# Transformer decoder block with two attention branches and a gated FFN

A Trainium2 kernel in Tile, and a series of changes to it. Each change is traced through the code, then its result is given.

The kernel computes one decoder block for 256 tokens of width 1024: RMS norm, two eight-head attention branches, sigmoid branch gates, an output projection and a convolution-gated FFN. The weight matrices other than `wf` stream in as 2048-column chunks through the three `raw` slots. `load` splits each 1024-column half into a float32r high part on ScalarE and a remainder on VectorE, held in the six `whi` and six `wlo` slots. `use(c, h)` loads five halves ahead and pops one pair. Each product with a streamed weight then takes three matmuls (high by high, high by low, low by high) into one of eight PSUM banks. Tile derives the semaphores and the slot reuse from the tiles that each instruction reads and writes, and TensorE keeps the written order through `manual_schedule`.

## The inputs

The reference program's inputs, by name, type and shape:

~~~text
x: float32 [1, 256, 1024]
attn_norm_g: float32 [1, 1024]
w_in: float32 [1, 1024, 5128]
b_forget: float32 [1, 8]
b_gate: float32 [1, 2, 1024]
moba_q_norm_g: float32 [1, 64]
moba_k_norm_g: float32 [1, 64]
fox_q_norm_g: float32 [1, 64]
fox_k_norm_g: float32 [1, 64]
w_branch_moba: float32 [1, 512, 1024]
w_branch_fox: float32 [1, 512, 1024]
w_out: float32 [1, 1024, 1024]
ffn_norm_g: float32 [1, 1024]
w_ffn_up: float32 [1, 1024, 5632]
ffn_conv_w: float32 [1, 3, 2816]
ffn_conv_b: float32 [1, 2816]
w_ffn_down: float32 [1, 2816, 1024]
~~~

## The kernel

This version passes the check below.

~~~python
from contextlib import ExitStack
import numpy as np
import concourse.bass as bass
import concourse.tile as tile
from concourse import mybir
from concourse._compat import with_exitstack
F32 = mybir.dt.float32
F32R = mybir.dt.float32r
BF16 = mybir.dt.bfloat16
AF = mybir.ActivationFunctionType
ALU = mybir.AluOpType
AX = mybir.AxisListType
PSUM = bass.MemoryType.PSUM
DRAM = bass.MemoryType.DRAM
P = 128
S = 256
NT = 2
D = 1024
KT = D // P
HD = 64
NH = 8
W4 = 512
DFF = 2816
NF = DFF // P
EPS = 1e-6
BIG = 1e30
HALF = 8
RB, HB, AHEAD = 3, 6, 5
NWARM = 9
GAPS = (128, 192)
XCUT = {0: [slice(0, 1)], 1: [slice(1, 2)], 2: [slice(2, 4)], 4: [slice(4, 6)], 6: [slice(6, 8)]}
C_G2, C_BG, C_CW, C_CB, C_QG, C_BF, C_GR = 0, 8, 24, 90, 112, 116, 124
C_END = 156
@with_exitstack
def decoder_block(ctx, tc, a, out):
    nc = tc.nc
    sb = ctx.enter_context(tc.tile_pool(name="sb", bufs=1))
    ps = ctx.enter_context(tc.tile_pool(name="ps", bufs=1, space=PSUM))
    dr = ctx.enter_context(tc.tile_pool(name="dr", bufs=1, space=DRAM))
    ctx.enter_context(tc.manual_schedule(engines={mybir.EngineType.PE}))
    def T(shape, tag, bufs=1, dt=F32):
        return sb.tile(shape, dt, tag=tag, bufs=bufs, name=tag)
    def bank():
        return ps.tile([P, 512], F32, tag="bank", bufs=8, name="bank")
    def gap(tag, n):
        nc.gpsimd.memset(T([P, n // 4], tag), 0.0)
    gap("gap0", GAPS[0])
    for tag in ("whi", "wlo"):
        T([P, 1024], tag, HB, F32R)
    gap("gap1", GAPS[1])
    for tag in ("xh", "xl", "oh", "ol"):
        T([P, KT, S], tag, 1, F32R)
    for tag in ("qT", "kT", "aT"):
        T([P, 4, S], tag, 1, F32R)
    nc.scalar.preload_act_table_set("natural_log_exp_and_others")
    chunks = [("qkv", m, h) for m in range(6) for h in range(2)]
    chunks += [("wg", c) for c in range(KT)]
    chunks += [("wb", c) for c in range(4)]
    chunks += [("wo", c) for c in range(4)]
    for j in range(NF // 2):
        chunks += [("wu", 2 * j), ("wu", 2 * j + 1)]
        if j > 0:
            chunks.append(("wd", j - 1))
    chunks.append(("wd", NF // 2 - 1))
    pos = {c: i for i, c in enumerate(chunks)}
    split = {}
    state = {"next": 0, "raw": None}
    def load(upto):
        while state["next"] <= min(upto, 2 * len(chunks) - 1):
            i, h = divmod(state["next"], 2)
            c = chunks[i]
            n = 2 if i < 2 else 1
            if h == 0:
                w = 512 if i < 2 else 1024 if i == 2 else 2048
                src = a[c[0]]
                for j in c[1:]:
                    src = src[j]
                raw = state["raw"] = T([P, 2048], "raw", RB)
                for j in range(2048 // w):
                    if i < 2:
                        for k in XCUT.get(4 * i + j, ()):
                            load_x(k)
                    nc.sync.dma_start(raw[:, j * w:(j + 1) * w], src[:, j * w:(j + 1) * w])
            raw = state["raw"][:, h * 1024:(h + 1) * 1024]
            hi = T([P, 1024], "whi", HB, F32R)
            lo = T([P, 1024], "wlo", HB, F32R)
            w = 1024 // n
            for j in range(n):
                s = slice(j * w, (j + 1) * w)
                if i < 2:
                    split_x(2 * (2 * i + h) + j)
                nc.scalar.activation(hi[:, s], raw[:, s], AF.Copy)
                nc.vector.tensor_tensor(lo[:, s], raw[:, s], hi[:, s].bitcast(F32), op=ALU.subtract)
            split[c, h] = (hi, lo)
            state["next"] += 1
    def use(c, h):
        load(2 * pos[c] + h + AHEAD)
        return split.pop((c, h))
    def use4(c, h):
        return [w.rearrange("p (k m i) -> p k m i", k=4, i=2) for w in use(c, h)]
    sm = T([P, C_END], "sm")
    g1 = T([P, KT], "g1")
    nc.scalar.dma_start(g1, a["g1"])
    def col(c, n=1):
        return sm[:, c:c + n]
    xT = T([P, KT, S], "xT")
    xh = T([P, KT, S], "xh", 1, F32R)
    xl = T([P, KT, S], "xl", 1, F32R)
    def load_x(k):
        nc.sync.dma_start(xT[:, k], a["xT"][:, k])
    def split_x(k):
        g = g1[:, k:k + 1]
        if k == 0:
            nc.vector.tensor_scalar_mul(xh[:, k], xT[:, k], g)
        else:
            nc.scalar.activation(xh[:, k], xT[:, k], AF.Copy, scale=g)
        nc.vector.scalar_tensor_tensor(xl[:, k], xT[:, k], g, xh[:, k].bitcast(F32), op0=ALU.mult, op1=ALU.subtract)
    warm = T([P, 512], "sq", 2, BF16)
    nc.vector.memset(warm, 0.0)
    wp = bank()
    for j in range(NWARM):
        nc.tensor.matmul(wp, warm[:, 0:P], warm, start=True, stop=True)
    load(3)
    nc.sync.dma_start(sm, a["smalls"])
    ones1 = T([P, 1], "ones1")
    nc.vector.memset(ones1, 1.0)
    xsq = []
    for j in range(2):
        q = T([P, 4, S], "qn", 2)
        xsq.append(q)
        nc.scalar.activation(q, xT[:, 4 * j:4 * j + 4], AF.Square)
    xss = T([P, 3, 512], "bias")
    nc.gpsimd.tensor_tensor(xss[:, 0], xsq[0][:, 0:2].rearrange("p k t -> p (k t)"), xsq[0][:, 2:4].rearrange("p k t -> p (k t)"), op=ALU.add)
    nc.gpsimd.tensor_tensor(xss[:, 1], xsq[1][:, 0:2].rearrange("p k t -> p (k t)"), xsq[1][:, 2:4].rearrange("p k t -> p (k t)"), op=ALU.add)
    nc.gpsimd.tensor_tensor(xss[:, 2], xss[:, 0], xss[:, 1], op=ALU.add)
    nc.gpsimd.tensor_tensor(xss[:, 0, 0:S], xss[:, 2, 0:S], xss[:, 2, S:2 * S], op=ALU.add)
    load(7)
    cst = T([P, 840], "cst")
    nc.sync.dma_start(cst, a["consts"])
    ident = cst[:, 0:128]
    tri = cst[:, 128:256]
    ones = cst[:, 256:384]
    mask3 = cst[:, 384:768]
    cos2 = cst[:, 768:832].rearrange("p (t c) -> p t c", t=NT)
    sel = cst[:, 832:840]
    wfr = T([P, KT, NH], "wfr")
    nc.sync.dma_start(wfr, a["wf"])
    def rsqrt_mean(dst, ss, n, shape, tag, bufs=2):
        w = T([P, 3] + shape, tag, bufs)
        v, y, t = w[:, 0], w[:, 1], w[:, 2]
        nc.vector.tensor_scalar(v, ss, 1.0 / n, EPS, op0=ALU.mult, op1=ALU.add)
        nc.scalar.activation(t, v, AF.Ln)
        nc.scalar.activation(y, t, AF.Exp, scale=-0.5)
        nc.vector.scalar_tensor_tensor(t, v, -0.5, y, op0=ALU.mult, op1=ALU.mult)
        nc.vector.tensor_tensor(t, t, y, op=ALU.mult)
        nc.vector.scalar_tensor_tensor(dst, t, 1.5, y, op0=ALU.add, op1=ALU.mult)
    rs = T([P, NT], "rs")
    rope = []
    def norm1():
        ssp = bank()
        for t in range(NT):
            nc.tensor.matmul(ssp[:, t:t + 1], xss[:, 0, t * P:(t + 1) * P], ones1, start=True, stop=True)
        rsqrt_mean(rs, ssp[:, 0:NT], D, [NT], "rsv")
        for i in range(2):
            gr = sm[:, C_GR + 16 * i:C_GR + 16 * (i + 1)][:, None, :].to_broadcast([P, NT, 16])
            rc = T([P, NT, 16], f"rc{i}")
            rsn = T([P, NT, 16], f"rsn{i}")
            nc.vector.tensor_tensor(rc, cos2[:, :, 0:16], gr, op=ALU.mult)
            nc.vector.tensor_tensor(rsn, cos2[:, :, 16:32], gr, op=ALU.mult)
            rope.append((rc, rsn))
    V = T([P, NT, 2 * W4], "V")
    def project(m, pt, h):
        for hh in range(2):
            wh, wl = use(("qkv", m, h), hh)
            for k2 in range(2):
                k = 4 * h + 2 * hh + k2
                rh, rl = wh[:, k2 * 512:(k2 + 1) * 512], wl[:, k2 * 512:(k2 + 1) * 512]
                for i, (lhs, rhs) in enumerate(((xh, rh), (xh, rl), (xl, rh))):
                    for t in range(NT):
                        nc.tensor.matmul(pt[t], lhs[:, k, t * P:(t + 1) * P], rhs, start=(k == 0 and i == 0), stop=(k == KT - 1 and i == 2))
    def finish_v(pt, m):
        for t in range(NT):
            nc.scalar.activation(V[:, t, m * W4:(m + 1) * W4], pt[t], AF.Copy, scale=rs[:, t:t + 1])
    def finish_qk(pt, br, isk):
        qn = T([P, NT, NH, HD], "qn", 2)
        ss = T([P, NT, NH], "ss", 2)
        for t in range(NT):
            sq = T([P, W4], "sq", 2)
            nc.scalar.activation(sq, pt[t], AF.Square, scale=rs[:, t:t + 1])
            nc.vector.tensor_reduce(ss[:, t], sq.rearrange("p (h d) -> p h d", h=NH), axis=AX.X, op=ALU.add)
        f = T([P, NT, NH], "qf", 2)
        rsqrt_mean(f.rearrange("p t h -> p (t h)"), ss.rearrange("p t h -> p (t h)"), HD, [NT * NH], "qfv")
        for t in range(NT):
            nc.vector.tensor_scalar(f[:, t], f[:, t], rs[:, t:t + 1], 1.0 if isk else -HD ** -0.5, op0=ALU.mult, op1=ALU.mult)
            nc.vector.tensor_tensor(qn[:, t], pt[t].rearrange("p (h d) -> p h d", h=NH),
                                    f[:, t, :, None].to_broadcast([P, NH, HD]), op=ALU.mult)
        if br == 0:
            rc, rsn = rope[isk]
            p1 = T([P, NT, NH, 16], "p1", 1)
            p2 = T([P, NT, NH, 16], "p2", 1)
            x16 = qn[:, :, :, 0:16]
            nc.vector.tensor_tensor(p1, x16, rc[:, :, None, :].to_broadcast([P, NT, NH, 16]), op=ALU.mult)
            nc.vector.tensor_tensor(p2, x16, rsn[:, :, None, :].to_broadcast([P, NT, NH, 16]), op=ALU.mult)
            nc.vector.tensor_tensor(qn[:, :, :, 0:8], p1[:, :, :, 0:8], p2[:, :, :, 8:16], op=ALU.add)
            nc.vector.tensor_tensor(qn[:, :, :, 8:16], p1[:, :, :, 8:16], p2[:, :, :, 0:8], op=ALU.add)
        return qn
    qT = T([P, 4, S], "qT")
    kT = T([P, 4, S], "kT")
    halves = (slice(0, HD), slice(HD, P))
    def turn_qk(qn, br, isk):
        g = col(C_QG + 2 * br + isk)
        tp = banks()
        for t in range(NT):
            for b in range(4):
                for h, r in enumerate(halves):
                    src = qn[r, t, 2 * b:2 * b + 2].rearrange("p h d -> p (h d)")
                    nc.tensor.transpose(tp[h][:, (4 * t + b) * HD:(4 * t + b + 1) * HD], src, ident[r, r])
        dst = (kT if isk else qT).rearrange("p b (t h c) -> p h t b c", t=NT, h=2)
        for h in range(2):
            src = tp[h].rearrange("p (t b c) -> p t b c", t=NT, b=4)
            if h == 0:
                nc.scalar.activation(dst[:, h], src, AF.Copy, scale=g)
            else:
                nc.vector.tensor_scalar_mul(dst[:, h], src, g)
    bias = T([P, NH, 384], "bias")
    cc = T([P, NT, NH], "cc")
    fg = {}
    def forget_a():
        wfg = T([P, KT, 32], "wfg")
        nc.gpsimd.memset(wfg, 0.0)
        nc.vector.tensor_tensor(wfg[:, :, 0:NH], wfr, g1[:, :, None].to_broadcast([P, KT, NH]), op=ALU.mult)
        fp = bank()
        for k in range(KT):
            r = slice(32 * (k % 4), 32 * (k % 4 + 1))
            nc.tensor.matmul(fp[r, :S], wfg[:, k], xT[:, k], start=(k < 4), stop=(k >= 4))
        fs = T([P, 2, 384], "pT", 4)[:, 0, 0:S]
        nc.vector.tensor_copy(fs, fp[:, :S])
        fg["fs"] = fs
    def forget_b():
        fs = fg["fs"]
        ft = bank()
        for t in range(NT):
            nc.tensor.matmul(ft[:, t * NH:(t + 1) * NH], fs[:, t * P:(t + 1) * P], sel, start=True, stop=True)
        z = T([P, NT, NH], "z")
        for t in range(NT):
            nc.vector.scalar_tensor_tensor(z[:, t], ft[:, t * NH:(t + 1) * NH], rs[:, t:t + 1], col(C_BF, NH), op0=ALU.mult, op1=ALU.add)
        az = T([P, NT, NH], "az")
        nc.scalar.activation(az, z, AF.Abs)
        e = T([P, NT, NH], "ez")
        nc.scalar.activation(e, az, AF.Exp, scale=-1.0)
        u = T([P, NT, NH], "uz")
        nc.vector.tensor_scalar_add(u, e, 1.0)
        l = T([P, NT, NH], "lz")
        nc.scalar.activation(l, u, AF.Ln)
        d = T([P, NT, NH], "dz")
        nc.vector.scalar_tensor_tensor(d, u, -1.0, e, op0=ALU.add, op1=ALU.subtract)
        r = T([P, NT, NH], "rz")
        nc.vector.reciprocal(r, u)
        nc.vector.tensor_tensor(d, d, r, op=ALU.mult)
        nc.vector.tensor_tensor(l, l, d, op=ALU.subtract)
        lf = T([P, NT, NH], "lf")
        nc.vector.scalar_tensor_tensor(lf, z, 0.0, l, op0=ALU.min, op1=ALU.subtract)
        fg["lf"] = lf
    def forget_c():
        lf = fg["lf"]
        cp = bank()
        nc.tensor.matmul(cp[:, 0:8], tri, lf[:, 0], start=True, stop=True)
        nc.tensor.matmul(cp[:, 8:16], ones, lf[:, 0], start=True, stop=False)
        nc.tensor.matmul(cp[:, 8:16], tri, lf[:, 1], start=False, stop=True)
        nc.vector.tensor_copy(cc, cp[:, 0:16].rearrange("p (t h) -> p t h", t=NT))
    def forget_d():
        ctp = bank()
        for t in range(NT):
            nc.tensor.transpose(ctp[:8, t * P:(t + 1) * P], cc[:, t], ident)
        cT = T([P, 2, 384], "pT", 4)[:NH, 0, 0:S]
        nc.vector.tensor_copy(cT, ctp[:8, :S])
        cd = dr.tile([NH, S], F32, name="cd")
        nc.scalar.dma_start(cd, cT)
        cB = T([P, NH, S], "raw", RB)
        nc.scalar.dma_start(cB, bass.AP(tensor=cd.tensor, offset=cd.offset, ap=[[0, P], [S, NH], [1, S]]))
        fg["cB"] = cB
    def forget_bias():
        for j, (kb, t) in enumerate([(0, 0), (0, 1), (1, 1)]):
            dst = bias[:, :, j * P:(j + 1) * P]
            nc.vector.tensor_tensor(dst, fg["cB"][:, :, kb * P:(kb + 1) * P], cc[:, t, :, None].to_broadcast([P, NH, P]), op=ALU.subtract)
            if j != 1:
                nc.vector.tensor_tensor(dst, dst, mask3[:, None, 0:128].to_broadcast([P, NH, P]), op=ALU.add)
    oh = T([P, KT, S], "oh", 1, F32R)
    ol = T([P, KT, S], "ol", 1, F32R)
    probs = {}
    last_exp = []
    def scores(br, pairs):
        sps = [banks() for _ in pairs]
        for t in range(NT):
            ts, us = slice(t * P, (t + 1) * P), slice(0, (t + 1) * P)
            for pair, sp in zip(pairs, sps):
                for j, r in enumerate(halves):
                    nc.tensor.matmul(sp[j][:, t * P:t * P + (t + 1) * P], qT[r, pair, ts], kT[r, pair, us], start=True, stop=True)
        for pair, sp in zip(pairs, sps):
            softmax(br, pair, sp)
    def softmax(br, pair, sps):
        s = T([P, 2, 384], "s", 4)
        nm = T([P, 2, 2], "nm", 4)
        l = T([P, 2, 2], "l", 4)
        for j in range(2):
            h = 2 * pair + j
            sp = sps[j]
            for i, c in enumerate((slice(0, 128), slice(128, 384))):
                nc.vector.tensor_tensor_reduce(s[:, j, c], sp[:, c], mask3[:, c] if br == 0 else bias[:, h, c],
                                               scale=1.0, scalar=3e38, op0=ALU.add, op1=ALU.min, accum_out=nm[:, j, i:i + 1])
            for i, c in enumerate((slice(0, 128), slice(128, 384))):
                last_exp[:] = [nc.scalar.activation(s[:, j, c], s[:, j, c], AF.Exp, scale=-1.0, bias=nm[:, j, i:i + 1], accum_out=l[:, j, i:i + 1])]
        r = T([P, 2, 2], "r", 4)
        nc.vector.reciprocal(r, l)
        for j in range(2):
            for i, c in enumerate((slice(0, 128), slice(128, 384))):
                nc.vector.tensor_scalar_mul(s[:, j, c], s[:, j, c], r[:, j, i:i + 1])
        probs[br, pair] = s
    def turn(br, pair):
        s = probs.pop((br, pair))
        pT = T([P, 2, 384], "pT", 4)
        tp = banks()
        for j in range(2):
            for b in range(3):
                for h, r in enumerate(halves):
                    nc.tensor.transpose(tp[h][:, (3 * j + b) * HD:(3 * j + b + 1) * HD], s[r, j, b * P:(b + 1) * P], ident[r, r])
        dst = pT.rearrange("p j (b h c) -> p h j b c", b=3, h=2)
        for h in range(2):
            nc.scalar.activation(dst[:, h], tp[h][:, 0:384].rearrange("p (j b c) -> p j b c", j=2, b=3), AF.Copy)
        probs[br, pair] = pT
    def values(br):
        for pp in range(2):
            op = bank()
            for i, c in enumerate((slice(0, 256), slice(256, 384))):
                for q in range(2):
                    pair = 2 * pp + q
                    for j, r in enumerate(halves):
                        vc = br * W4 + (2 * pair + j) * HD
                        nc.tensor.matmul(op[r, q * S + i * P:(q + 1) * S], V[:, i, vc:vc + HD], probs[br, pair][:, j, c],
                                         start=(i == 0 and q == 0), stop=(i == 1 and q == 1))
            b = slice(4 * br + 2 * pp, 4 * br + 2 * pp + 2)
            o2 = op.rearrange("p (b t) -> p b t", b=2)
            nc.scalar.activation(oh[:, b], o2, AF.Copy)
            nc.vector.tensor_tensor(ol[:, b], o2, oh[:, b].bitcast(F32), op=ALU.subtract)
    gates = T([P, KT, 2, S], "gates")
    rsB = T([P, S], "rsB")
    def rs_row():
        rp = bank()
        for t in range(NT):
            nc.tensor.matmul(rp[:, t * P:(t + 1) * P], rs[:, t:t + 1].to_broadcast([P, P]), ident, start=True, stop=True)
        nc.vector.tensor_copy(rsB, rp[:, 0:S])
    def twin(kind, c, dst, mh, ml):
        for h in range(2):
            wh, wl = use4((kind, c), h)
            for i in range(2):
                o = dst[:, i * S:(i + 1) * S]
                for k4 in range(4):
                    k = 4 * h + k4
                    nc.tensor.matmul(o, wh[:, k4, :, i], mh[:, k], start=(k == 0 and i == 0), stop=False)
                    nc.tensor.matmul(o, wh[:, k4, :, i], ml[:, k], start=False, stop=False)
                    nc.tensor.matmul(o, wl[:, k4, :, i], mh[:, k], start=False, stop=(k == KT - 1 and i == 1))
    def gate(c):
        gp = bank()
        twin("wg", c, gp, xh, xl)
        nc.vector.tensor_tensor(gates[:, c], gp.rearrange("p (b t) -> p b t", b=2), rsB[:, None, :].to_broadcast([P, 2, S]), op=ALU.mult)
    def gate_sigmoid(c):
        for br in range(2):
            i = nc.scalar.activation(gates[:, c, br], gates[:, c, br], AF.Sigmoid, bias=col(C_BG + br * KT + c))
            after(i, last_exp[0])
    def after(i, j):
        tc.add_manual_dep(i.ins, j.ins.name, mybir.DependencyInfo(mybir.DependencyClass.NoSync, mybir.DependencyReason.DATA), reason="order")
    def banks():
        return [bank() for _ in range(NT)]
    pq, pk, pv = banks(), banks(), banks()
    project(0, pq, 0)
    project(0, pq, 1)
    project(1, pk, 0)
    norm1()
    rs_row()
    forget_a()
    qn = finish_qk(pq, 0, 0)
    project(1, pk, 1)
    kn = finish_qk(pk, 0, 1)
    project(2, pv, 0)
    forget_b()
    turn_qk(qn, 0, 0)
    project(2, pv, 1)
    turn_qk(kn, 0, 1)
    finish_v(pv, 0)
    pq, pk, pv = banks(), banks(), banks()
    project(3, pq, 0)
    forget_c()
    scores(0, (0, 1))
    project(3, pq, 1)
    qn = finish_qk(pq, 1, 0)
    forget_d()
    scores(0, (2, 3))
    project(4, pk, 0)
    turn(0, 0)
    turn(0, 1)
    project(4, pk, 1)
    kn = finish_qk(pk, 1, 1)
    turn(0, 2)
    turn(0, 3)
    turn_qk(qn, 1, 0)
    project(5, pv, 0)
    forget_bias()
    values(0)
    project(5, pv, 1)
    turn_qk(kn, 1, 1)
    finish_v(pv, 1)
    gate(0)
    scores(1, (0, 1))
    gate(1)
    scores(1, (2, 3))
    gate(2)
    gate(3)
    turn(1, 0)
    turn(1, 1)
    gate(4)
    turn(1, 2)
    turn(1, 3)
    gate(5)
    values(1)
    gate(6)
    gate(7)
    for c in range(KT):
        gate_sigmoid(c)
    mh = T([P, KT, S], "xh", 1, F32R)
    ml = T([P, KT, S], "xl", 1, F32R)
    for c in range(4):
        bp = banks()
        for br in range(2):
            wh, wl = use4(("wb", c), br)
            for j in range(2):
                o = bp[j][:, br * S:(br + 1) * S]
                for k in range(4):
                    nc.tensor.matmul(o, wh[:, k, :, j], oh[:, 4 * br + k], start=(k == 0), stop=False)
                    nc.tensor.matmul(o, wh[:, k, :, j], ol[:, 4 * br + k], start=False, stop=False)
                    nc.tensor.matmul(o, wl[:, k, :, j], oh[:, 4 * br + k], start=False, stop=(k == 3))
        for j in range(2):
            b = 2 * c + j
            m2 = T([P, 2, S], "sq", 2)
            nc.vector.tensor_tensor(m2, bp[j].rearrange("p (b t) -> p b t", b=2), gates[:, b], op=ALU.mult)
            nc.vector.tensor_tensor(m2[:, 0], m2[:, 0], m2[:, 1], op=ALU.add)
            nc.scalar.activation(mh[:, b], m2[:, 0], AF.Copy)
            nc.vector.tensor_tensor(ml[:, b], m2[:, 0], mh[:, b].bitcast(F32), op=ALU.subtract)
    hh = T([P, KT, S], "oh", 1, F32R)
    hl = T([P, KT, S], "ol", 1, F32R)
    acc = [bank() for _ in range(4)]
    x1 = xT
    sqs = T([P, S], "sqs")
    for c in range(4):
        for h in range(2):
            wh, wl = use4(("wo", c), h)
            j = 2 * (c % 2) + h
            for i in range(2):
                o = acc[j][:, i * S:(i + 1) * S]
                for k4 in range(4):
                    k = 4 * (c // 2) + k4
                    nc.tensor.matmul(o, wh[:, k4, :, i], mh[:, k], start=(k == 0 and i == 0), stop=False)
                    nc.tensor.matmul(o, wh[:, k4, :, i], ml[:, k], start=False, stop=False)
                    nc.tensor.matmul(o, wl[:, k4, :, i], mh[:, k], start=False, stop=(k == KT - 1 and i == 1))
            if c >= 2:
                xx = x1[:, 2 * j:2 * j + 2]
                nc.vector.tensor_tensor(xx, acc[j].rearrange("p (b t) -> p b t", b=2), xx, op=ALU.add)
                for b in (2 * j, 2 * j + 1):
                    g = col(C_G2 + b)
                    nc.scalar.activation(hh[:, b], x1[:, b], AF.Copy, scale=g)
                    nc.vector.scalar_tensor_tensor(hl[:, b], x1[:, b], g, hh[:, b].bitcast(F32), op0=ALU.mult, op1=ALU.subtract)
                sq = T([P, 2, S], "sq", 2)
                nc.scalar.activation(sq, xx, AF.Square)
                if j == 0:
                    nc.gpsimd.tensor_tensor(sqs, sq[:, 0], sq[:, 1], op=ALU.add)
                else:
                    nc.gpsimd.tensor_tensor(sqs, sqs, sq[:, 0], op=ALU.add)
                    nc.gpsimd.tensor_tensor(sqs, sqs, sq[:, 1], op=ALU.add)
    sp = bank()
    rs2 = T([P, S], "rs2")
    acts = {}
    def up(f):
        up_ = bank()
        twin("wu", f, up_, hh, hl)
        if f == 0:
            nc.tensor.matmul(sp[:, 0:S], ones, sqs, start=True, stop=True)
            rsqrt_mean(rs2, sp[:, 0:S], D, [S], "pT", 4)
        ev = T([P, 2, S], "sq", 2)
        nc.vector.tensor_tensor(ev, up_.rearrange("p (b t) -> p b t", b=2), rs2[:, None, :].to_broadcast([P, 2, S]), op=ALU.mult)
        u, g = ev[:, 0], ev[:, 1]
        w = T([P, 3, S], "s", 4)
        cv, sl, av = w[:, 0], w[:, 1], w[:, 2]
        nc.scalar.activation(cv, g, AF.Identity, scale=col(C_CW + 2 * NF + f), bias=col(C_CB + f))
        nc.vector.scalar_tensor_tensor(cv[:, 1:], g[:, 0:S - 1], col(C_CW + NF + f), cv[:, 1:], op0=ALU.mult, op1=ALU.add)
        nc.vector.scalar_tensor_tensor(cv[:, 2:], g[:, 0:S - 2], col(C_CW + f), cv[:, 2:], op0=ALU.mult, op1=ALU.add)
        nc.scalar.activation(sl, cv, AF.Silu)
        nc.vector.tensor_tensor(av, u, sl, op=ALU.mult)
        if f % 2 == 0:
            acts[f // 2] = T([P, 4, S], ("qT", "kT", "aT")[f // 2 % 3], 1, F32R)
        ah, al = acts[f // 2][:, f % 2], acts[f // 2][:, 2 + f % 2]
        nc.scalar.activation(ah, av, AF.Copy)
        nc.vector.tensor_tensor(al, av, ah.bitcast(F32), op=ALU.subtract)
    acc = [bank() for _ in range(5)]
    yy = T([P, KT, S], "gates")
    def down(p):
        ac = acts.pop(p)
        last = p == NF // 2 - 1
        w2 = [use4(("wd", p), h) for h in range(2)]
        order = [(h, d) for d in ((0, 1), (2, 3), (4, 5), (6,), (7,)) for h in range(2)] if last else [(h, (d,)) for h in range(2) for d in range(KT)]
        for h, ds in order:
            wh, wl = w2[h]
            ah, al = ac[:, h], ac[:, 2 + h]
            for d in ds:
                b = 4 if d == 7 else d // 2
                c = d % 2 if d < 6 else 0
                o = acc[b][:, c * S:(c + 1) * S]
                e, i = divmod(d, 2)
                nc.tensor.matmul(o, wh[:, e, :, i], ah, start=(p == 0 and h == 0 and c == 0), stop=False)
                nc.tensor.matmul(o, wh[:, e, :, i], al, start=False, stop=False)
                nc.tensor.matmul(o, wl[:, e, :, i], ah, start=False, stop=(last and h == 1 and d == ds[-1]))
            if last and h == 1:
                n = len(ds)
                y = yy[:, ds[0]:ds[0] + n]
                nc.vector.tensor_tensor(y, acc[b][:, 0:n * S].rearrange("p (b t) -> p b t", b=n), x1[:, ds[0]:ds[0] + n], op=ALU.add)
                nc.sync.dma_start(out[:, ds[0]:ds[0] + n], y)
    for j in range(NF // 2):
        up(2 * j)
        up(2 * j + 1)
        if j > 0:
            down(j - 1)
    down(NF // 2 - 1)
def _layout(i):
    f = np.float32
    x = i["x"][0]
    w = i["w_in"][0]
    k128 = lambda m: m.reshape(-1, P, m.shape[1]).transpose(1, 0, 2)
    c = np.ascontiguousarray
    a = {"xT": c(k128(x.T))}
    qkv = w[:, :6 * W4].reshape(2, 4, P, 6, W4)
    a["qkv"] = c(qkv.transpose(3, 0, 2, 1, 4).reshape(6, 2, P, 2048))
    a["wf"] = c(k128(w[:, 6 * W4:6 * W4 + NH]))
    wg = w[:, 6 * W4 + NH:].reshape(KT, P, 2, KT, P)
    a["wg"] = c(wg.transpose(3, 1, 0, 4, 2).reshape(KT, P, 2048))
    wb = np.concatenate([i["w_branch_moba"][0], i["w_branch_fox"][0]]).reshape(KT, P, 4, 2, P)
    a["wb"] = c(wb.transpose(2, 1, 0, 4, 3).reshape(4, P, 2048))
    wo = i["w_out"][0].reshape(2, 4, P, 2, 2, 2, P)
    a["wo"] = c(wo.transpose(0, 3, 2, 4, 1, 6, 5).reshape(4, P, 2048))
    wu = i["w_ffn_up"][0].reshape(KT, P, 2, NF, P)
    a["wu"] = c(wu.transpose(3, 1, 0, 4, 2).reshape(NF, P, 2048))
    a["wd"] = c(i["w_ffn_down"][0].reshape(NF // 2, 2, P, 4, 2, P).transpose(0, 2, 1, 3, 5, 4).reshape(NF // 2, P, 2048))
    sm = np.empty((P, C_END), f)
    a["g1"] = c(i["attn_norm_g"][0].reshape(KT, P).T)
    sm[:, C_G2:C_G2 + 8] = i["ffn_norm_g"][0].reshape(KT, P).T
    sm[:, C_BG:C_BG + 16] = i["b_gate"][0].reshape(2 * KT, P).T
    sm[:, C_CW:C_CW + 66] = i["ffn_conv_w"][0].reshape(3 * NF, P).T
    sm[:, C_CB:C_CB + 22] = i["ffn_conv_b"][0].reshape(NF, P).T
    gm = ["moba_q_norm_g", "moba_k_norm_g", "fox_q_norm_g", "fox_k_norm_g"]
    for j, n in enumerate(gm):
        sm[0:64, C_QG + j] = sm[64:128, C_QG + j] = i[n][0]
        if j < 2:
            sm[0:16, C_QG + j] = sm[64:80, C_QG + j] = 1.0
            sm[:, C_GR + 16 * j:C_GR + 16 * (j + 1)] = i[n][0][None, 0:16]
    sm[:, C_BF:C_BF + 8] = i["b_forget"][0][None]
    a["smalls"] = sm
    cs = np.zeros((P, 840), f)
    cs[:, 0:128] = np.eye(P)
    tri = np.tril(np.ones((P, P), f))
    cs[:, 128:256] = tri.T
    cs[:, 256:384] = 1.0
    mask = np.where(tri > 0, f(0), f(BIG))
    cs[:, 384:512] = mask
    cs[:, 640:768] = mask
    inv = np.power(f(500000.0), -np.arange(HALF, dtype=f) * f(2.0) / f(16)).astype(f)
    ang = np.arange(S, dtype=f)[:, None] * inv[None]
    co, si = np.cos(ang), np.sin(ang)
    tab = np.concatenate([co, co, si, -si], 1).reshape(NT, P, 32).transpose(1, 0, 2)
    cs[:, 768:832] = tab.reshape(P, 64)
    cs[np.arange(P) % 32 < NH, 832 + np.arange(P)[np.arange(P) % 32 < NH] % 32] = 1.0
    a["consts"] = cs
    return a
def kernel(**inputs):
    import concourse.bacc as bacc
    from concourse.bass_utils import run_bass_kernel_spmd
    inputs = {k: np.asarray(v) for k, v in inputs.items()}
    arrays = _layout(inputs)
    nc = bacc.Bacc("TRN2", target_bir_lowering=False, num_devices=1, dynamic_dma_scratch_size=4096)
    args = {n: nc.dram_tensor("in_" + n, v.shape, mybir.dt.from_np(v.dtype), kind="ExternalInput").ap() for n, v in arrays.items()}
    out = nc.dram_tensor("out_0", (P, KT, S), F32, kind="ExternalOutput").ap()
    with tile.TileContext(nc) as tc:
        decoder_block(tc, args, out)
    r = run_bass_kernel_spmd(nc, [{"in_" + n: v for n, v in arrays.items()}], core_ids=[0])
    return np.ascontiguousarray(r.results[0]["out_0"].transpose(2, 1, 0)).reshape(1, S, D)
~~~

## The check

Each version is built for the chip and then run in the instruction-level simulator with its race detector on. The run must end, and the outputs must be finite and agree with the reference within bounds. A version can fail by a data race (a PSUM bank conflict among them), a semaphore race, a deadlock, NaN or inf, wrong values, a read of memory that it has not written, or a refusal by the build. The simulator fills memory that was never written with NaN and refuses most reads of bytes that still belong to an earlier tile. Tile gives a tile its slot at its first write; tiles of one tag take their slots in the order in which the code first writes them, while other ready work may be reordered; a deadlock over slots is found when the kernel is built.

## Change 1, to the kernel above

~~~diff
--- before.py
+++ after.py
@@ -96,8 +96,6 @@
     def use(c, h):
         load(2 * pos[c] + h + AHEAD)
         return split.pop((c, h))
-    def use4(c, h):
-        return [w.rearrange("p (k m i) -> p k m i", k=4, i=2) for w in use(c, h)]
     sm = T([P, C_END], "sm")
     g1 = T([P, KT], "g1")
     nc.scalar.dma_start(g1, a["g1"])
@@ -351,14 +349,15 @@
         nc.vector.tensor_copy(rsB, rp[:, 0:S])
     def twin(kind, c, dst, mh, ml):
         for h in range(2):
-            wh, wl = use4((kind, c), h)
+            wh, wl = use((kind, c), h)
             for i in range(2):
                 o = dst[:, i * S:(i + 1) * S]
                 for k4 in range(4):
                     k = 4 * h + k4
-                    nc.tensor.matmul(o, wh[:, k4, :, i], mh[:, k], start=(k == 0 and i == 0), stop=False)
-                    nc.tensor.matmul(o, wh[:, k4, :, i], ml[:, k], start=False, stop=False)
-                    nc.tensor.matmul(o, wl[:, k4, :, i], mh[:, k], start=False, stop=(k == KT - 1 and i == 1))
+                    w = slice(k4 * 256 + i * P, k4 * 256 + (i + 1) * P)
+                    nc.tensor.matmul(o, wh[:, w], mh[:, k], start=(k == 0 and i == 0), stop=False)
+                    nc.tensor.matmul(o, wh[:, w], ml[:, k], start=False, stop=False)
+                    nc.tensor.matmul(o, wl[:, w], mh[:, k], start=False, stop=(k == KT - 1 and i == 1))
     def gate(c):
         gp = bank()
         twin("wg", c, gp, xh, xl)
@@ -431,13 +430,14 @@
     for c in range(4):
         bp = banks()
         for br in range(2):
-            wh, wl = use4(("wb", c), br)
+            wh, wl = use(("wb", c), br)
             for j in range(2):
                 o = bp[j][:, br * S:(br + 1) * S]
                 for k in range(4):
-                    nc.tensor.matmul(o, wh[:, k, :, j], oh[:, 4 * br + k], start=(k == 0), stop=False)
-                    nc.tensor.matmul(o, wh[:, k, :, j], ol[:, 4 * br + k], start=False, stop=False)
-                    nc.tensor.matmul(o, wl[:, k, :, j], oh[:, 4 * br + k], start=False, stop=(k == 3))
+                    w = slice(k * 256 + j * P, k * 256 + (j + 1) * P)
+                    nc.tensor.matmul(o, wh[:, w], oh[:, 4 * br + k], start=(k == 0), stop=False)
+                    nc.tensor.matmul(o, wh[:, w], ol[:, 4 * br + k], start=False, stop=False)
+                    nc.tensor.matmul(o, wl[:, w], oh[:, 4 * br + k], start=False, stop=(k == 3))
         for j in range(2):
             b = 2 * c + j
             m2 = T([P, 2, S], "sq", 2)
@@ -452,15 +452,16 @@
     sqs = T([P, S], "sqs")
     for c in range(4):
         for h in range(2):
-            wh, wl = use4(("wo", c), h)
+            wh, wl = use(("wo", c), h)
             j = 2 * (c % 2) + h
             for i in range(2):
                 o = acc[j][:, i * S:(i + 1) * S]
                 for k4 in range(4):
                     k = 4 * (c // 2) + k4
-                    nc.tensor.matmul(o, wh[:, k4, :, i], mh[:, k], start=(k == 0 and i == 0), stop=False)
-                    nc.tensor.matmul(o, wh[:, k4, :, i], ml[:, k], start=False, stop=False)
-                    nc.tensor.matmul(o, wl[:, k4, :, i], mh[:, k], start=False, stop=(k == KT - 1 and i == 1))
+                    w = slice(k4 * 256 + i * P, k4 * 256 + (i + 1) * P)
+                    nc.tensor.matmul(o, wh[:, w], mh[:, k], start=(k == 0 and i == 0), stop=False)
+                    nc.tensor.matmul(o, wh[:, w], ml[:, k], start=False, stop=False)
+                    nc.tensor.matmul(o, wl[:, w], mh[:, k], start=False, stop=(k == KT - 1 and i == 1))
             if c >= 2:
                 xx = x1[:, 2 * j:2 * j + 2]
                 nc.vector.tensor_tensor(xx, acc[j].rearrange("p (b t) -> p b t", b=2), xx, op=ALU.add)
@@ -504,7 +505,7 @@
     def down(p):
         ac = acts.pop(p)
         last = p == NF // 2 - 1
-        w2 = [use4(("wd", p), h) for h in range(2)]
+        w2 = [use(("wd", p), h) for h in range(2)]
         order = [(h, d) for d in ((0, 1), (2, 3), (4, 5), (6,), (7,)) for h in range(2)] if last else [(h, (d,)) for h in range(2) for d in range(KT)]
         for h, ds in order:
             wh, wl = w2[h]
@@ -513,10 +514,10 @@
                 b = 4 if d == 7 else d // 2
                 c = d % 2 if d < 6 else 0
                 o = acc[b][:, c * S:(c + 1) * S]
-                e, i = divmod(d, 2)
-                nc.tensor.matmul(o, wh[:, e, :, i], ah, start=(p == 0 and h == 0 and c == 0), stop=False)
-                nc.tensor.matmul(o, wh[:, e, :, i], al, start=False, stop=False)
-                nc.tensor.matmul(o, wl[:, e, :, i], ah, start=False, stop=(last and h == 1 and d == ds[-1]))
+                w = slice(d * P, (d + 1) * P)
+                nc.tensor.matmul(o, wh[:, w], ah, start=(p == 0 and h == 0 and c == 0), stop=False)
+                nc.tensor.matmul(o, wh[:, w], al, start=False, stop=False)
+                nc.tensor.matmul(o, wl[:, w], ah, start=False, stop=(last and h == 1 and d == ds[-1]))
             if last and h == 1:
                 n = len(ds)
                 y = yy[:, ds[0]:ds[0] + n]
@@ -539,14 +540,14 @@
     a["qkv"] = c(qkv.transpose(3, 0, 2, 1, 4).reshape(6, 2, P, 2048))
     a["wf"] = c(k128(w[:, 6 * W4:6 * W4 + NH]))
     wg = w[:, 6 * W4 + NH:].reshape(KT, P, 2, KT, P)
-    a["wg"] = c(wg.transpose(3, 1, 0, 4, 2).reshape(KT, P, 2048))
-    wb = np.concatenate([i["w_branch_moba"][0], i["w_branch_fox"][0]]).reshape(KT, P, 4, 2, P)
-    a["wb"] = c(wb.transpose(2, 1, 0, 4, 3).reshape(4, P, 2048))
-    wo = i["w_out"][0].reshape(2, 4, P, 2, 2, 2, P)
-    a["wo"] = c(wo.transpose(0, 3, 2, 4, 1, 6, 5).reshape(4, P, 2048))
+    a["wg"] = c(wg.transpose(3, 1, 0, 2, 4).reshape(KT, P, 2048))
+    wb = np.concatenate([i["w_branch_moba"][0], i["w_branch_fox"][0]]).reshape(KT, P, 4, 256)
+    a["wb"] = c(wb.transpose(2, 1, 0, 3).reshape(4, P, 2048))
+    wo = i["w_out"][0].reshape(2, 4, P, 2, 2, 256)
+    a["wo"] = c(wo.transpose(0, 3, 2, 4, 1, 5).reshape(4, P, 2048))
     wu = i["w_ffn_up"][0].reshape(KT, P, 2, NF, P)
-    a["wu"] = c(wu.transpose(3, 1, 0, 4, 2).reshape(NF, P, 2048))
-    a["wd"] = c(i["w_ffn_down"][0].reshape(NF // 2, 2, P, 4, 2, P).transpose(0, 2, 1, 3, 5, 4).reshape(NF // 2, P, 2048))
+    a["wu"] = c(wu.transpose(3, 1, 0, 2, 4).reshape(NF, P, 2048))
+    a["wd"] = c(i["w_ffn_down"][0].reshape(NF // 2, 2, P, D).transpose(0, 2, 1, 3).reshape(NF // 2, P, 2048))
     sm = np.empty((P, C_END), f)
     a["g1"] = c(i["attn_norm_g"][0].reshape(KT, P).T)
     sm[:, C_G2:C_G2 + 8] = i["ffn_norm_g"][0].reshape(KT, P).T
~~~

The change removes `use4`, stores `wg`, `wb`, `wo`, `wu` and `wd` with each 128-column block contiguous in `_layout`, and slices those blocks directly in every matmul that reads them. Two things are to be checked: whether each new transpose in `_layout` puts the columns where the matching `w` slice reads them, and whether every consumer of the five re-laid arrays has moved to the new indexing.

Half `h` of a chunk is `raw[:, h * 1024:(h + 1) * 1024]`, so in `twin` the slice `w` reads chunk column k * 256 + i * 128 + m, with k = 4 * h + k4. `wg` and `wu` are transposed by `(3, 1, 0, 2, 4)`, which orders the free columns k, i, m with strides 256, 128 and 1. `wb` by `(2, 1, 0, 3)` gives (4 * br + k) * 256 + j * 128 + m. `wo` by `(0, 3, 2, 4, 1, 5)` gives h * 1024 + k4 * 256 + i * 128 + m, in chunk 2 * (c // 2) + c % 2. `wd` gives h * 1024 + d * 128 + m, and `down` reads `slice(d * P, (d + 1) * P)`. Every block lies where its slice points.

`use4` had four callers: `twin`, the `wb` loop, the `wo` loop and `w2` in `down`. Each now calls `use` with the same key, so the `load` bound and the popped `split` entry are unchanged. The tiles are `[P, 1024]`, and the largest slice ends at 1024. `twin` serves both `wg` and `wu`; `load` copies columns in place; `project` reads `qkv`, whose layout is untouched. No strided reader remains.

Verdict: it passes the check.

Result: the version passed the check.

## Change 2, to the kernel above

~~~diff
--- before.py
+++ after.py
@@ -431,13 +431,14 @@
     for c in range(4):
         bp = banks()
         for br in range(2):
-            wh, wl = use4(("wb", c), br)
+            wh, wl = use(("wb", c), br)
             for j in range(2):
                 o = bp[j][:, br * S:(br + 1) * S]
                 for k in range(4):
-                    nc.tensor.matmul(o, wh[:, k, :, j], oh[:, 4 * br + k], start=(k == 0), stop=False)
-                    nc.tensor.matmul(o, wh[:, k, :, j], ol[:, 4 * br + k], start=False, stop=False)
-                    nc.tensor.matmul(o, wl[:, k, :, j], oh[:, 4 * br + k], start=False, stop=(k == 3))
+                    w = slice(k * 256 + j * P, k * 256 + (j + 1) * P)
+                    nc.tensor.matmul(o, wh[:, w], oh[:, 4 * br + k], start=(k == 0), stop=False)
+                    nc.tensor.matmul(o, wh[:, w], ol[:, 4 * br + k], start=False, stop=False)
+                    nc.tensor.matmul(o, wl[:, w], oh[:, 4 * br + k], start=False, stop=(k == 3))
         for j in range(2):
             b = 2 * c + j
             m2 = T([P, 2, S], "sq", 2)
~~~

The change makes the `wb` loop take its weights from `use` and slice 128 contiguous columns per `k` and `j`, in place of the strided `use4` view. Two things are to be checked: whether the column order that `_layout` gives `a["wb"]` is the one the slice `w` reads, and whether `use(("wb", c), br)` loads and pops the same `split` entries as before.

`_layout` still reshapes `wb` to `(KT, P, 4, 2, P)` and stores `wb.transpose(2, 1, 0, 4, 3)`, so the free order is row block, m, j. Output channel 256 * c + 128 * j + m sits at column k * 256 + 2 * m + j of its half: the two 128-channel blocks alternate column by column. The slice `w` takes columns k * 256 + 128 * j + n for n from 0 to 127. Output partition n of `bp[j]` therefore receives channel 256 * c + 128 * (n % 2) + 64 * j + n // 2. For j = 0 and n = 1 that is channel 256 * c + 128 instead of 256 * c + 1. Only n = 0 of j = 0 and n = 127 of j = 1 are in place, 2 channels of 256.

`use4` itself called `use(c, h)` once, so the `load` bound and the popped key are unchanged. Both tiles are `[P, 1024]`, and the largest slice ends at 1024, inside written data.

The permuted sums are multiplied by `gates[:, b]`, which holds the natural channel order, and `mh[:, b]` is contracted with `wo` rows in natural order. Wrong finite values reach `x1` and `out`.

Verdict: it gives wrong values.

Result: the version gave wrong values.

~~~text
output 0 (1, 256, 1024): relative error 1.392e+00 (under 2e-2 is asked for); farthest at (0, 246, 756): 49.8897819519043 for -35.62409973144531
~~~

## Change 3, to the kernel above

~~~diff
--- before.py
+++ after.py
@@ -351,14 +351,15 @@
         nc.vector.tensor_copy(rsB, rp[:, 0:S])
     def twin(kind, c, dst, mh, ml):
         for h in range(2):
-            wh, wl = use4((kind, c), h)
+            wh, wl = use((kind, c), h)
             for i in range(2):
                 o = dst[:, i * S:(i + 1) * S]
                 for k4 in range(4):
                     k = 4 * h + k4
-                    nc.tensor.matmul(o, wh[:, k4, :, i], mh[:, k], start=(k == 0 and i == 0), stop=False)
-                    nc.tensor.matmul(o, wh[:, k4, :, i], ml[:, k], start=False, stop=False)
-                    nc.tensor.matmul(o, wl[:, k4, :, i], mh[:, k], start=False, stop=(k == KT - 1 and i == 1))
+                    w = slice(k4 * 256 + i * P, k4 * 256 + (i + 1) * P)
+                    nc.tensor.matmul(o, wh[:, w], mh[:, k], start=(k == 0 and i == 0), stop=False)
+                    nc.tensor.matmul(o, wh[:, w], ml[:, k], start=False, stop=False)
+                    nc.tensor.matmul(o, wl[:, w], mh[:, k], start=False, stop=(k == KT - 1 and i == 1))
     def gate(c):
         gp = bank()
         twin("wg", c, gp, xh, xl)
~~~

The change makes `twin` take its weights from `use` and slice 128 contiguous columns per `k4` and `i`, while the other weight loops keep `use4`. Two things are to be checked: whether the `(tile, tile)` pair from `use` reaches `twin` with the same `load` and `split` order as before, and whether `_layout` stores `wg` and `wu` in the column order that `w` selects.

`use4` called `use(c, h)` once and only viewed the two tiles it returned. `twin` now makes that call itself with key `((kind, c), h)`, so `load(2 * pos[c] + h + AHEAD)` runs with the same bound and `split.pop` takes the same pair. The tiles are `[P, 1024]`, and the last slice ends at 3 * 256 + 256 = 1024, so every element read has been written.

`_layout` stores `wg` and `wu` with `transpose(3, 1, 0, 4, 2)`, so the free order is k, m, i, and weight column m of part i sits at k4 * 256 + 2 * m + i. The slice `w` reads k4 * 256 + 128 * i + n. Partition n of output half i therefore receives part n % 2, column 64 * i + n // 2: even partitions hold part 0 and odd ones part 1, in both halves.

For `wg`, each half of `gp` mixes the two branches' gates, while `gate_sigmoid` adds the bias of branch `br` at natural partitions. For `wu`, `u, g = ev[:, 0], ev[:, 1]` are each half value and half gate. The convolution, the Silu and the natural-order `wd` rows then act on the wrong channels, so `out` holds wrong finite values.

Verdict: it gives wrong values.

Result: the version gave wrong values.

~~~text
output 0 (1, 256, 1024): relative error 1.352e+00 (under 2e-2 is asked for); farthest at (0, 91, 733): 41.685733795166016 for -44.96762466430664
~~~
